# A change to a kernel

A Trainium2 kernel in raw Bass. Each change is traced through the code before it is run; then its result is given, and at the end why.

## The inputs

From the reference program:

~~~python
D_MODEL = 1024
BATCH = 1
SEQ = 256
DEPTH = 2
CHUNK = 64
N_A_LAYERS = DEPTH // 2
N_B_LAYERS = DEPTH - N_A_LAYERS
RWKV_HEAD = 64
RWKV_HEADS = D_MODEL // RWKV_HEAD
DECAY_LORA = 64
A_LORA = 64
GATE_LORA = 160
LNX_EPS = 64e-5
DA_HEAD_DIM = 64
DA_HEADS = D_MODEL // (2 * DA_HEAD_DIM)
DA_V_DIM = 2 * DA_HEAD_DIM
ROPE_DIM = DA_HEAD_DIM // 4
ROPE_THETA = 500000.0
Q_BLOCK = 128
SUBLN_EPS = 1e-5
D_FF = ((8 * D_MODEL + 3 * 256 - 1) // (3 * 256)) * 256
NORM_EPS = 1e-6
DEPTH_2 = 1
GRID_W = 64
CTX_LEN = 256
HG_DIM = 128
HG_WIDTH = D_MODEL // 2
HG_HEADS = HG_WIDTH // HG_DIM
MLP_WIDTH = D_MODEL - HG_WIDTH
MLP_HEADS = 4
MLP_DIM = MLP_WIDTH // MLP_HEADS
MLP_CHUNK = 128
SCAN_CHUNK = 32
MIX_WIDTH = HG_WIDTH + MLP_WIDTH
PROJ_WIDTH = 5 * HG_WIDTH + 2 * MLP_WIDTH
D_FF_2 = 2816
CONV_W = 3
EPS = 1e-6
_drawn_inputs = setup_inputs
def setup_inputs(seed=0):
    out = dict(first_inputs(seed))
    for name, value in second_inputs(seed + 1).items():
        if name != "x":
            out[name + "_2"] = value
    return out
def setup_inputs(seed=0):
    import zlib
    import numpy as np
    out = dict(_drawn_inputs(seed))
    spreads = {}
    factors = {'rw_w1': 3.411,
     'rw_w2': 3.428,
     'rw_lnx_w': 4.044,
     'kv_g': 3.62,
     'k_norm_g': 5.536,
     'da_q_norm_g': 5.339,
     'da_lam_q2': 3.422,
     'da_subln_g': 5.789,
     'ctx_2': 8.0,
     'c_ctx_2': 8.0,
     'b_ada_2': 3.47,
     'norm_mix_2': 2.689,
     'norm_ffn_2': 2.844,
     'hg_norm_2': 6.037,
     'sgu_norm_g_2': 4.995,
     'sgu_norm_b_2': 8.0,
     'b_spatial_2': 5.621,
     'conv_b_2': 8.0}
    for name, (base, spread) in spreads.items():
        noise = np.random.default_rng([zlib.crc32(name.encode()), seed]).standard_normal(out[name].shape)
        drawn = base * np.exp(spread * noise) if base else spread * noise
        out[name] = __import__('jax').numpy.asarray(drawn.astype(out[name].dtype))
    for name, factor in factors.items():
        out[name] = (out[name] * factor).astype(out[name].dtype)
    return out
~~~

## The kernel

This version passes the check below. Parts that the changes do not touch are left out, as marked.

~~~python
import concourse.bass as bass
from concourse import mybir
from contextlib import ExitStack
import math
import numpy as np
F32 = mybir.dt.float32
F32R = mybir.dt.float32r
I32 = mybir.dt.int32
ALU = mybir.AluOpType
ACT = mybir.ActivationFunctionType
AXX = mybir.AxisListType.X
P = 128
D = 1024
KT = D // P
S = 256
TT = S // P
CH = 64
FF = 2816
FT = FF // P
# ... lines 20 to 34 left out
NBANK = 8
# ... lines 36 to 78 left out
def stream():
    out = []
    def wide(stage, n, name=None, first=0):
        out.extend((stage, i, half, "wide", W_AT[name or stage][0] + first + i) for i in range(n) for half in range(2))
    def ffn(n):
        for c in range(PAIR_N):
            out.extend((f"gu{n}", c, half, "wide", W_AT[f"gu{n}"][0] + c) for half in range(2))
            if c >= LAG:
                out.append((f"dn{n}", c - LAG, 0, "down", PAIR_N * n + c - LAG))
        out.extend((f"dn{n}", c, 0, "down", PAIR_N * n + c) for c in range(PAIR_N - LAG, PAIR_N))
    wide("k", 2)
    wide("lora1", 1)
    for stage, i, half in (("v", 0, 0), ("v", 0, 1), ("r", 0, 0), ("v", 1, 0), ("v", 1, 1), ("r", 0, 1), ("r", 1, 0), ("r", 1, 1)):
# ... lines 92 to 113 left out
    if stage in ("v", "av", "ctx") or (stage == "in" and i in IN_TOKENS):
        return KT // 2, 512
    return KT, S
def build(nc, wide, down, x_t, ctx_t, cols, cons, rows, w_sp, out):
    with ExitStack() as ctx:
        place_of = {}
        sbuf_at = [(nc.sbuf_base + 63) // 64 * 64]
        def sb(name, shape, dt=F32):
            place_of[name] = sbuf_at[0]
            sbuf_at[0] += (math.prod(shape[1:]) * 4 + 63) // 64 * 64
            return nc.alloc_sbuf_tensor_at(name, shape, dt, offset=place_of[name])
# ... lines 125 to 127 left out
        def sem(name):
            if name not in sems:
                sems[name] = ctx.enter_context(nc.semaphore(name))
            return sems[name]
        ring = sb("ring", [P, RING, HALF])
        high = sb("high", [P, HIGHS, HALF], F32R)
        resid = sb("resid", [P, KT, S])
        col = sb("col", [P, NCOL])
# ... lines 136 to 141 stand in the diff
        part = [rounded(f"part{i}", f"buf{i}", [P, KT, S]) for i in range(12)]
        banks = [ctx.enter_context(nc.psum_tensor(f"bank{i}", [P, 512], F32)) for i in range(NBANK)]
        def pcol(name, i=0, n=1):
            return col[:, COL_AT[name][0] + i:COL_AT[name][0] + i + n]
# ... lines 146 to 149 left out
        def piece(t, j):
            return flat(t)[:, 512 * j:512 * (j + 1)]
# ... lines 152 to 155 left out
        ident = const("ident")
        jobs = {}
        uses = [0] * NBANK
        turn = {}
        def place_at(key, b):
            jobs[key] = (b, uses[b])
            uses[b] += 1
        def place(key, among=tuple(range(NBANK))):
            turn[among] = turn.get(among, -1) + 1
            place_at(key, among[turn[among] % len(among)])
# ... lines 166 to 170 left out
        def unit_job(stage, i, half, key):
            unit_end[UNIT_NO[(stage, i, half)]] = key
        def plan_proj(name):
            for c in range(2):
                for j in range(2):
                    place((name, 2 * c + j))
                    unit_job(name, c, j, (name, 2 * c + j))
        def plan_tokens(stage, c, keys, among=tuple(range(NBANK))):
# ... lines 179 to 204 left out
        for cb in range(KT):
# ... lines 206 to 242 left out
        place_at(("yc", 3), 4)
        place_at(("yvar", 3), 5)
# ... lines 245 to 258 stand in the diff
                place((n, j), among)
        plan_tokens("av", 1, [("av", 2), ("av", 3)], (2, 3))
# ... lines 261 to 278 left out
                for j in range(3):
                    place(("aosum", j), HEAD_BANKS)
# ... lines 281 to 287 stand in the diff
        def plan_in(d, half):
            if d in IN_TOKENS:
# ... lines 290 to 329 left out
        free = [sem(f"bank_free{b}") for b in range(NBANK)]
        slot_full = [sem(f"slot_full{r}") for r in range(RING)]
        def bank_of(key):
            return banks[jobs[key][0]]
        def wait_full(eng, key):
            b, use = jobs[key]
            eng.wait_ge(full[b], use + 1)
        def wait_freed(eng, key):
            b, use = jobs[key]
            eng.wait_ge(free[b], use + 1)
# ... lines 340 to 353 left out
            def go(self, ins):
                self.n += 1
                ins.then_inc(self.sem, 1)
# ... lines 357 to 361 left out
        def spread(ap, shape):
            return ap.unsqueeze(1).to_broadcast(shape)
# ... lines 364 to 374 left out
        def value_of(name):
            return buf[LOW_BUF[name]]
        def low_of(name):
            return part[LOW_BUF[name]]
        def high_of(name):
            return part[HIGH_BUF[name]]
        def part_value(name, j):
            return 4 * SPLITS.index(name) + j + 1
# ... lines 383 to 397 left out
        NORM_SQ = [buf[4], buf[9], buf[9], buf[9], buf[10], buf[9], buf[10], buf[9]]
        ak_t, aq_t, ao_t = buf[4], buf[6], buf[9]
        k_sq, q_sq, ao_sq = buf[7], buf[9], buf[3]
        av_tok = buf[5][:, :, :].rearrange("p (t a) b -> p t (a b)", t=TT)
        turn_t = buf[8]
        prob = buf[7][:, :, :].rearrange("p (w i q) n -> p w i (q n)", w=2, i=2)
        Q_COLS = [slice(0, P), slice(P, 3 * P)]
        prob_t = buf[8][:, :, :].rearrange("p (w a) n -> p w (a n)", w=2)
        def act_value(f):
            return buf[2][:, f % ACTS, :]
        def act_low(f):
            return part[2][:, f % ACTS, :]
        def act_high(f):
            return part[5][:, f % ACTS, :]
        def wait_act_slot(eng, n, f):
            if f >= ACTS:
# ... lines 414 to 419 stand in the diff
        f_c = work[:, 0, :, :].rearrange("p (d t) n -> p d t n", d=2)
        v_c = work[:, 1, 0:2, :]
        k_c = buf[10][:, :, :].rearrange("p (d t a) n -> p d t (a n)", d=2, t=TT)
# ... lines 423 to 436 left out
        gain = tiny[:, 112:136]
# ... lines 438 to 441 left out
        sums = tiny[:, 176:184].rearrange("p (w n) -> p w n", w=2)
        lam_t = tiny[:, 184:186]
        neg_lam = tiny[:, 186:187]
# ... lines 445 to 450 stand in the diff
        HG_SCALE = float(P) ** -0.5
        def ada_w(c, half):
            return flat(buf[(9 if c < ADA_BOTH else 3) + half]).rearrange("p (e n) -> p e n", n=D)
        silu_row = flat(buf[7]).rearrange("p (c n) -> p c n", c=2)
        def load_c(eng, n):
            at = ROW_AT["c"][0]
            eng.dma_start(silu_row[:, 0:n, :].rearrange("p c n -> p (c n)"), rows[0:1, at:at + n * D].partition_broadcast(P)).then_inc(sem("c_in"), 16)
        def load_x(eng, j):
            eng.dma_start(resid[:, 2 * j:2 * j + 2, :], x_t[:, 2 * j:2 * j + 2, :]).then_inc(sem(f"x_in{j}"), 16)
        with nc.Block() as block:
            @block.sync
            def _(sp):
# ... lines 463 to 468 left out
                for u, (stage, i, half, which, at) in enumerate(UNITS):
# ... lines 470 to 476 left out
                    if which == "down":
                        src = down[at].rearrange("p (k n) -> p k n", n=n)
                    elif n == S:
                        src = wide[at].rearrange("p (k n) -> p k n", k=KT)[:, :, n * half:n * (half + 1)]
                    else:
                        src = wide[at][:, k * n * half:k * n * (half + 1)].rearrange("p (k n) -> p k n", n=n)
                    sp.dma_start(unit_views(u)[0], src).then_inc(slot_full[u % RING], 16)
                for t in range(KT):
                    sp.wait_ge(sem("out_ready"), t + 1)
                    sp.dma_start(out[:, t, :], resid[:, t, :]).then_inc(sem("out_done"), 16)
                sp.wait_ge(sem("out_done"), 16 * KT)
            @block.tensor
            def _(pe):
                mm = nc.tensor.matmul
                def open_bank(key):
                    b, use = jobs[key]
                    if use > 0:
                        pe.wait_ge(free[b], use)
                    return banks[b]
                def close(ins, key):
                    ins.then_inc(full[jobs[key][0]], 1)
                def arrived(stage, i, half):
                    u = UNIT_NO[(stage, i, half)]
                    pe.wait_ge(sem("unit_low"), u + 1)
                    if stage in SHARED:
                        pe.wait_ge(sem("unit_low_rest"), FT * SHARED.index(stage) + 2 * i + half + 1)
# ... lines 503 to 510 left out
                def wait_part(name, kt):
                    pe.wait_ge(sem("part_low"), part_value(name, kt // 2))
                def norm(n):
                    bank = open_bank(("norm", n))
                    for kt in range(KT):
                        if kt % 2 == 0:
                            pe.wait_ge(sem("norm_sq"), 4 * n + kt // 2 + 1)
                        last = mm(bank[:, 0:S], const("ones"), NORM_SQ[n][:, kt, :], start=kt == 0, stop=kt == KT - 1)
                    close(last, ("norm", n))
# ... lines 520 to 525 left out
                def unit_columns(bank, w, x, first):
# ... lines 527 to 529 left out
                    for kt in range(KT):
                        wait_part(x, kt)
                        for half in range(2):
# ... lines 533 to 544 stand in the diff
                        if not half:
                            for t in range(TT):
                                open_bank(keys[t])
# ... lines 548 to 563 left out
                def gate_up(n, c):
                    for i in range(2):
                        w = arrived(f"gu{n}", c, i)
# ... lines 567 to 572 stand in the diff
                    mm(bank, wh, act_high(f), start=f == 0 and cb % 2 == 0, stop=False, skip_group_check=True)
                    mm(bank, wh, act_low(f), start=False, stop=False, skip_group_check=True)
                    return mm(bank, wl, act_high(f), start=False, stop=f == FT - 1, skip_group_check=True)
                def down_pair(n, c):
# ... lines 577 to 580 left out
                    for f in (2 * c, 2 * c + 1):
                        pe.wait_ge(sem("act_ready"), FT * n + f + 1)
# ... lines 583 to 585 left out
                def feed_forward(n, after_gate=lambda c: None, after_first=lambda: None):
# ... lines 587 to 592 left out
                    for cb in range(KT):
                        if cb == 1:
                            after_first()
                        for f in range(FT - 2 * LAG, FT):
                            if cb == 0:
                                pe.wait_ge(sem("act_ready"), FT * n + f + 1)
# ... lines 599 to 609 left out
                for i, (c0, m, src) in enumerate([(0, 64, 1), (64, 64, 2), (128, 128, 3), (256, 32, 3)]):
                    bank = open_bank(("l1", i))
                    for kt in range(KT):
                        pe.wait_ge(sem("mix_in"), 4 * (src - 1) + kt // 2 + 1)
# ... lines 614 to 690 left out
                for p, pair in enumerate(PAIRS):
# ... lines 692 to 755 left out
                    for what in ("q0", "sa0", "st", "q1", "sa1", "yt"):
                        for g in pair:
# ... lines 758 to 791 left out
                            else:
                                for hd in range(2):
                                    o = hd * CH
                                    for c in range(2):
                                        dst = bank[o:o + CH, c * P:(c + 1) * P]
# ... lines 797 to 809 left out
                for i in (1, 2):
                    o_tiles(i, range(0, 6))
# ... lines 812 to 827 stand in the diff
                tokens("av", 1, [("av", 2), ("av", 3)], "hkv", False)
                def scores_of(h):
# ... lines 830 to 847 left out
                def context(pieces):
                    for d, half, t in pieces:
# ... lines 850 to 852 left out
                        for k in range(KT // 2):
                            kt = KT // 2 * half + k
                            wait_part("hc", kt)
                            last = split_mm(bank[:, :], tile_of("hc", kt, slice(t * P, (t + 1) * P)), [z[:, k, :] for z in w], kt == 0, kt == KT - 1)
# ... lines 857 to 867 left out
                for i in range(4):
                    wait_freed(pe, ("av", i))
# ... lines 870 to 880 left out
                            sum_heads(j)
# ... lines 882 to 888 stand in the diff
                        for d in range(2):
# ... lines 890 to 973 left out
                for j in range(2):
                    bank = open_bank(("go", j))
                    for i in range(2):
                        h = 2 * j + i
                        dst = bank[:, i * S:(i + 1) * S]
# ... lines 979 to 998 left out
            def _(eng):
# ... lines 1000 to 1004 left out
                def release(ins, key):
                    ins.then_inc(free[jobs[key][0]], 1)
                def split_to(n):
                    while done[0] < min(n, len(UNITS)):
                        u = done[0]
                        done[0] += 1
                        if UNITS[u][0] == "lora1":
                            eng.wait_ge(sem("unit_high"), u)
                            eng.sem_inc(sem("unit_high"), 1)
# ... lines 1014 to 1018 left out
                        act_(hi, raw, ACT.Copy).then_inc(sem("unit_high"), 1)
                def ahead(stage, i, half):
                    split_to(UNIT_NO[(stage, i, half)] + HIGHS + 1)
                def part_of(name, j):
                    eng.wait_ge(sem("part_raw"), part_value(name, j))
                    act_(piece(high_of(name), j), piece(value_of(name), j), ACT.Copy).then_inc(sem("part_high"), 1)
                def parts(name):
                    for j in range(4):
# ... lines 1027 to 1037 stand in the diff
                    root(n)
                def proj_out(name, dst):
                    for j in range(4):
# ... lines 1041 to 1051 stand in the diff
                    for key, dst in jobs_out:
                        wait_full(eng, key)
                        release(act_(dst, bank_of(key)[:, :], ACT.Ln, scale=1.0 / n, bias=eps), key)
                    for key, dst in jobs_out:
# ... lines 1056 to 1071 stand in the diff
                            between(f // 2)
                            if f // 2 >= LAG:
                                ahead(f"dn{n}", f // 2 - LAG, 0)
                def down(n, norm_no):
# ... lines 1076 to 1083 stand in the diff
                for j in (0, 1):
                    load_x(eng, j)
# ... lines 1086 to 1121 left out
                def key_square(p):
                    eng.wait_ge(sem("kk_ready"), p + 1)
                    act_(piece(b_t, p), piece(kk_t, p), ACT.Square).then_inc(sem("kk_sq"), 1)
# ... lines 1125 to 1167 left out
                for p, pair in enumerate(PAIRS):
# ... lines 1169 to 1207 left out
                    for what in ("q0", "sa0", "q1", "sa1", "yt"):
                        for g in pair:
                            key = (what, g)
                            wait_full(eng, key)
                            if what == "yt":
                                dst, src = y_t[:, g, :], bank_of(key)[:, 0:S]
                            else:
                                i = {"q0": 0, "sa0": 1, "q1": 3}.get(what)
                                dst = work[:, g % 2, 3, 0:P] if i is None else work[:, g % 2, 0, i * P:(i + 1) * P]
                                src = bank_of(key)[:, 0:P]
# ... lines 1218 to 1230 left out
                y_square(3)
                part_of("y", 2)
# ... lines 1233 to 1248 stand in the diff
                def silu_of(n):
                    eng.wait_ge(sem("c_in"), 16 * (3 - n))
                    act_(silu_row[:, 0:n, :], silu_row[:, 0:n, :], ACT.Silu).then_inc(sem("silu_c"), 1)
                def context_norm(c):
                    if c == 0:
                        silu_of(2)
                    if c == 9:
                        eng.wait_ge(sem("ctx_in"), 16)
                        eng.wait_ge(sem("ada_done"), 2 * ADA_BOTH)
                        for j in range(4):
# ... lines 1259 to 1283 stand in the diff
                    wait_freed(eng, ("ao", 2 * j))
                    wait_freed(eng, ("ao", 2 * j + 1))
                    act_(piece(ao_sq, j), piece(ao_t, j), ACT.Square).then_inc(sem("ao_sq"), 1)
# ... lines 1287 to 1291 left out
                def exps(h):
# ... lines 1293 to 1295 left out
                    for i in range(2):
                        key = ("s", h, i)
                        for qt in range(2):
                            n = 2 * qt + i
                            ins = act_(prob[:, h % 2, i, Q_COLS[qt]], bank_of(key)[:, Q_COLS[qt]], ACT.Exp, scale=ISS,
                                       bias=mx[:, h % 2, n:n + 1], accum_out=sums[:, h % 2, n:n + 1])
# ... lines 1302 to 1324 left out
                part_of("ao", 1)
                part_of("ao", 2)
# ... lines 1327 to 1334 stand in the diff
                    if c == 0:
                        silu_of(1)
                    if c == 1:
# ... lines 1338 to 1340 left out
                        act_(ck, cf, ACT.Sigmoid, scale=-1.0).then_inc(sem("gate_k"), 1)
                        eng.wait_ge(sem("gate_abs"), 1)
                        own.step(act_(c_log, c_log, ACT.Exp, scale=-1.0))
                        act_(c_log, c_log, ACT.Ln, bias=one_col).then_inc(sem("gate_log1p"), 1)
# ... lines 1345 to 1410 left out
                    act_(gate_tmp(f), gate_tmp(f), ACT.Gelu).then_inc(sem("gate"), 1)
                for f in range(FT):
# ... lines 1413 to 1419 left out
                    act_(gate_tmp(f), bank_of(key)[:, S:2 * S], ACT.Identity, scale=pcol("conv_w", 9 * f + TAPS.index((1, 1))),
                         bias=pcol("conv_b", f)).then_inc(sem("tap_in"), 1)
# ... lines 1422 to 1485 left out
            def _(eng):
# ... lines 1487 to 1489 left out
                def release(ins, key):
                    ins.then_inc(free[jobs[key][0]], 1)
                def split_to(n):
                    while done[0] < min(n, len(UNITS)):
                        u = done[0]
                        done[0] += 1
                        if UNITS[u][0] == "lora1":
                            eng.wait_ge(sem("unit_low"), u)
                            eng.sem_inc(sem("unit_low"), 1)
# ... lines 1499 to 1503 left out
                        v.tensor_tensor(low, raw, hi.bitcast(F32), ALU.subtract).then_inc(sem("unit_low"), 1)
                def ahead(stage, i, half):
                    split_to(UNIT_NO[(stage, i, half)] + HIGHS + 1)
                def low_piece(name, j):
                    eng.wait_ge(sem("part_high"), part_value(name, j))
                    v.tensor_tensor(piece(low_of(name), j), piece(value_of(name), j), piece(high_of(name), j).bitcast(F32), ALU.subtract).then_inc(sem("part_low"), 1)
# ... lines 1510 to 1512 left out
                def emit(ins, kt):
                    if kt % 2:
                        ins.then_inc(sem("part_raw"), 1)
                    else:
# ... lines 1517 to 1543 stand in the diff
                    for c in range(PAIR_N - LAG, PAIR_N):
                        ahead(f"dn{n}", c, 0)
                def plain_add(cb, bank):
                    return v.tensor_tensor(resid[:, cb, :], resid[:, cb, :], bank, ALU.add)
                def gated(n, f, cols):
                    key = ("gu", n, f)
# ... lines 1550 to 1564 stand in the diff
                sq = NORM_SQ[0]
                eng.wait_ge(sem("norm_sq"), 2)
                own.go(v.tensor_tensor(piece(sq, 0), piece(sq, 0), piece(sq, 1), ALU.add))
# ... lines 1568 to 1570 left out
                v.tensor_tensor(sq[:, 0, :], sq[:, 0, :], sq[:, 1, :], ALU.add).then_inc(sem("x_squares"), 1)
# ... lines 1572 to 1575 left out
                def shifted(j):
                    two = slice(2 * j, 2 * j + 2)
# ... lines 1578 to 1621 left out
                eng.wait_ge(sem("part_raw"), part_value("mix4", 3))
# ... lines 1623 to 1627 left out
                def keys_raw(p):
                    for kt in of_pair(p):
                        ins = v.tensor_scalar(kk_t[:, kt, :], k_t[:, kt, :], pcol("k_k", kt), None, ALU.mult)
# ... lines 1631 to 1644 left out
                def decay_ends(p):
                    own.settle()
                    two = slice(2 * p, 2 * p + 2)
# ... lines 1648 to 1695 left out
                    v.tensor_tensor(piece(y_t, j), piece(y_t, j), piece(g_t, j), ALU.mult).then_inc(sem("part_raw"), 1)
# ... lines 1697 to 1720 left out
                for p, pair in enumerate(PAIRS):
# ... lines 1722 to 1789 left out
                    elif p == 3:
# ... lines 1791 to 1794 left out
                        low_piece("y", 1)
                        gate_out(3)
# ... lines 1797 to 1803 stand in the diff
                    eng.wait_ge(sem("silu_c"), 1 if c < ADA_BOTH else 2)
                    for e in range(2):
# ... lines 1806 to 1809 left out
                    eng.sem_inc(sem("ada_done"), 1)
                def modulation_out(c, n):
                    at = 4 * c
                    m = 2 if c < ADA_BOTH else 1
                    own.step(v.tensor_tensor(ada[:, at:at + 4 * n, 0:m], ada[:, at:at + 4 * n, 0:m],
                                             pcol("b_ada", at, 4 * n).unsqueeze(2).to_broadcast([P, 4 * n, m]), ALU.add))
# ... lines 1816 to 1825 stand in the diff
                        own.settle()
                        for kt in (2 * j, 2 * j + 1):
                            emit(v.tensor_scalar(value_of(name)[:, kt, :], value_of(name)[:, kt, :], ada[:, 8 * part + kt, which:which + 1], None,
                                                 ALU.add), kt)
                    low_piece(name, 3)
# ... lines 1831 to 1853 stand in the diff
                    eng.wait_ge(sem("head_root"), 4 * i + 4)
                    v.scalar_tensor_tensor(flat(z), flat(z), pcol(("k_norm", "q_norm")[i]), flat(rs), ALU.mult, ALU.mult)\
# ... lines 1856 to 1862 left out
                def rope_keys():
# ... lines 1864 to 1868 left out
                    v.tensor_tensor(flat(ak_t), flat(ak_t), flat(turn_t), ALU.add).then_inc(sem("roped"), 1)
                    eng.wait_ge(sem("roped"), 1)
                def rope_queries(j):
# ... lines 1872 to 1875 left out
                    v.tensor_tensor(piece(aq_t, j), piece(aq_t, j), piece(turn_t, j), ALU.add).then_inc(sem("roped"), 1)
# ... lines 1877 to 1940 left out
                low_piece("ao", 1)
                low_piece("ao", 2)
# ... lines 1943 to 1949 stand in the diff
                        modulation(f - 2 + 2 * ADA_BOTH)
# ... lines 1951 to 1956 left out
                    if c == 2:
                        eng.wait_ge(sem("gate_log1p"), 1)
                        eng.wait_ge(sem("gate_k"), 1)
                        v.scalar_tensor_tensor(cf, cf, 0.0, c_log, ALU.min, ALU.subtract).then_inc(sem("ctx_log"), 1)
                    if c == 6:
                        for d in range(2):
# ... lines 1963 to 1969 stand in the diff
                down_resid(1, plain_add)
                norm_root(5)
                modulated(resid, "hx", 0, 0, 0)
# ... lines 1973 to 1975 left out
                for d in (1, 2):
# ... lines 1977 to 1981 left out
                    ins = v.scalar_tensor_tensor(reach_q[:, four, :], q_x, HG_SCALE, f_x[:, four, :], ALU.mult, ALU.mult)
                    own.go(ins) if d == 1 else ins.then_inc(sem("reach_ready"), 1)
                    if d == 1:
                        ahead("in", d, 1)
                v.tensor_tensor(k_sum, reach_k[:, 0:4, :], reach_k[:, 4:8, :], ALU.add).then_inc(sem("diag_ready"), 1)
# ... lines 1987 to 2042 left out
                def spatial_out():
                    for j in range(2):
                        key = ("z", j)
                        wait_full(eng, key)
                        for i in range(2):
                            h = 2 * j + i
                            dst = mix_t[:, h, :].rearrange("p (t n) -> p t n", t=TT)
                            ins = v.tensor_tensor(dst, bank_of(key)[:, i * S:(i + 1) * S].rearrange("p (t n) -> p t n", t=TT),
# ... lines 2051 to 2055 left out
                        v.tensor_tensor(piece(mix_t, j), piece(mix_t, j), piece(u_x, j), ALU.mult).then_inc(sem("part_raw"), 1)
# ... lines 2057 to 2092 left out
                    v.tensor_tensor(piece(mix_t, 2 + j), piece(o_t, j), piece(gate_x, j), ALU.mult).then_inc(sem("part_raw"), 1)
# ... lines 2094 to 2217 left out
~~~

## The check

Each version is built for the chip and then run in the instruction-level simulator with its race detector on. The run must end, and the outputs must be finite and agree with the reference within bounds. A version can fail by a data race, a semaphore race, a deadlock, NaN or inf, wrong values, a read of memory that it has not written, or a refusal by the build. The simulator fills memory that was never written with NaN and refuses most reads of bytes that still belong to an earlier tile.

## Change 1, to the kernel above

~~~diff
--- before.py
+++ after.py
@@ -136,6 +136,7 @@
         con = sb("con", [P, NCON])
         buf = [sb(f"buf{i}", [P, KT, S]) for i in range(12)]
         rstd = sb("rstd", [P, S])
+        rstd_c = sb("rstd_c", [P, S])
         tiny = sb("tiny", [P, 640])
         work = sb("work", [P, 2, 4, 512])
         ring_r = rounded("ring_r", "ring", [P, RING, HALF])
@@ -245,14 +246,19 @@
         for i in range(4):
             place_at(("o", i), (6, 7, 0, 1)[i])
             unit_job("o", i // 2, i % 2, ("o", i))
-        place(("norm", 1))
+        place_at(("norm", 1), 0)
         plan_ffn(0, lambda c: [("norm", 2)] if c == 10 else ())
+        place(("ak", 0))
         place(("norm", 3))
-        plan_proj("ak")
+        for i in range(1, 4):
+            place(("ak", i))
+        for i in range(4):
+            unit_job("ak", i // 2, i % 2, ("ak", i))
         plan_proj("aq")
         for n in ("aksum", "aqsum"):
             for j in range(4):
                 place((n, j))
+        place(("root_turned", 0))
         plan_tokens("av", 0, [("av", 0), ("av", 1)])
         for n, among in (("akrot", (0, 1, 2, 3)), ("aqrot", (6, 7, 4, 5))):
             for j in range(4):
@@ -281,7 +287,7 @@
         plan_ctx(CTX_PIECES[CTX_TAKEN[HEADS]:])
         place(("aosum", 3), VALUE_BANKS)
         plan_proj("awo")
-        place(("norm", 4))
+        place_at(("norm", 4), 0)
         plan_ffn(1, lambda c: [("csum", d, t) for d in range(2) for t in range(TT)] if c == 4 else
                  [("cstate", d) for d in range(2)] if c == 7 else ())
         place(("norm", 5))
@@ -414,6 +420,9 @@
                 wait_unit(eng, UNIT_NO[(f"dn{n}", (f - ACTS) // 2, 0)])
         def gate_tmp(f):
             return buf[8][:, f % 4, :]
+        def scaled(f):
+            return buf[8][:, 2 * (f % 4):2 * (f % 4) + 2, :]
+        GAINS = {"ffn0": "g_ffn0", "hkv": "kv_g", "hq": "g_mix1", "ffn1": "g_ffn1"}
         def grid(f):
             return buf[8][:, 4 + 2 * (f % 2):6 + 2 * (f % 2), :].rearrange("p a b -> p (a b)")[:, 0:6 * 66].rearrange("p (r c) -> p r c", c=66)
         ctx_r = buf[11]
@@ -445,6 +454,7 @@
         sub_col = tiny[:, 187:188]
         one_col, eps_norm, eps_lnx, eps_sub = (tiny[:, i:i + 1] for i in (188, 189, 190, 191))
         bn = tiny[:, 192:192 + 8 * 6].rearrange("p (a s) -> p a s", a=8)
+        root_tok = tiny[:, 104:106]
         bna = tiny[:, 240:256].rearrange("p (a s) -> p a s", a=8)
         lam_tmp = tiny[:, 256:384].rearrange("p (a n) -> p a n", a=2)
         ISS = CH ** -0.5
@@ -533,12 +543,14 @@
                             last = split_mm(bank[:, half * S:(half + 1) * S], [z[:, kt, half * P:(half + 1) * P] for z in w], tile_of(x, kt),
                                             kt + half == 0, kt == KT - 1, shared=True)
                     return last
-                def project(name, x):
+                def project(name, x, after_first=lambda: None):
                     for c in range(2):
                         for j in range(2):
                             w = arrived(name, c, j)
                             bank = open_bank((name, 2 * c + j))
                             close(unit_columns(bank, w, x, c + j == 0), (name, 2 * c + j))
+                            if c + j == 0:
+                                after_first()
                 def tokens(stage, i, keys, x, first, which=(0, 1)):
                     for half in which:
                         w = arrived(stage, i, half)
@@ -567,6 +579,8 @@
                         key = ("gu", n, 2 * c + i)
                         bank = open_bank(key)
                         close(unit_columns(bank, w, f"ffn{n}", c + i == 0), key)
+                        if c + i == 0 and n < 2:
+                            norm((1, 4)[n])
                 def down_tile(n, f, cb, w):
                     bank = banks[jobs[("dn", n, cb // 2)][0]][:, cb % 2 * S:(cb % 2 + 1) * S]
                     wl, wh = (z[:, f % 2, cb * P:(cb + 1) * P] for z in w)
@@ -812,16 +826,19 @@
                 for i in range(3):
                     o_tiles(i, range(6, KT))
                 o_tiles(3, range(0, KT))
-                norm(1)
                 def context_sums(c):
                     if c == 10:
                         norm(2)
                 feed_forward(0, context_sums)
-                norm(3)
-                project("ak", "hkv")
+                project("ak", "hkv", lambda: norm(3))
                 project("aq", "hq")
                 for i, name in enumerate(("aksum", "aqsum")):
                     sums_over(name, const("head_sum"), (k_sq, q_sq)[i], lambda j: pe.wait_ge(sem("head_sq"), 4 * i + j + 1))
+                bank = open_bank(("root_turned", 0))
+                pe.wait_ge(sem("norm_root"), 4)
+                for t in range(TT):
+                    last = nc.tensor.transpose(bank[:, t * P:(t + 1) * P], rstd[:, t * P:(t + 1) * P], ident)
+                close(last, ("root_turned", 0))
                 tokens("av", 0, [("av", 0), ("av", 1)], "hkv", False)
                 for i, name in enumerate(("akrot", "aqrot")):
                     sums_over(name, const("rope_swap"), (ak_t, aq_t)[i], lambda j: pe.wait_ge(sem("head_normed"), i + 1))
@@ -882,7 +899,6 @@
                 context(CTX_PIECES[CTX_TAKEN[HEADS]:])
                 sum_heads(3)
                 project("awo", "ao")
-                norm(4)
                 def context_states(c):
                     if c == 4:
                         pe.wait_ge(sem("ctx_log"), 1)
@@ -1027,11 +1043,15 @@
                         part_of(name, j)
                 def square(n, src, j):
                     act_(piece(NORM_SQ[n], j), piece(src, j), ACT.Square).then_inc(sem("norm_sq"), 1)
-                def root(n):
+                def root(n, dst=rstd):
                     wait_full(eng, ("norm", n))
-                    act_(rstd[:, :], bank_of(("norm", n))[:, 0:S], ACT.Ln, scale=1.0 / D, bias=eps_norm).then_inc(free[jobs[("norm", n)][0]], 1)
+                    act_(dst[:, :], bank_of(("norm", n))[:, 0:S], ACT.Ln, scale=1.0 / D, bias=eps_norm).then_inc(free[jobs[("norm", n)][0]], 1)
                     wait_freed(eng, ("norm", n))
-                    act_(rstd[:, :], rstd[:, :], ACT.Exp, scale=-0.5).then_inc(sem("norm_root"), 1)
+                    act_(dst[:, :], dst[:, :], ACT.Exp, scale=-0.5).then_inc(sem("norm_root"), 1)
+                def gained_high(name, j):
+                    for kt in (2 * j, 2 * j + 1):
+                        ins = act_(high_of(name)[:, kt, :], resid[:, kt, :], ACT.Identity, scale=pcol(GAINS[name], kt))
+                        ins.then_inc(sem("part_high"), 1) if kt % 2 else own.go(ins)
                 def norm(n, src):
                     for j in range(4):
                         square(n, src, j)
@@ -1041,11 +1061,15 @@
                         wait_full(eng, (name, j))
                         release(act_(piece(dst, j), bank_of((name, j))[:, :], ACT.Copy), (name, j))
                         ahead(name, j // 2, j % 2)
-                def tokens_out(stage, c, keys, dst):
+                def tokens_out(stage, c, keys, dst, scale=lambda t: 1.0):
                     ahead(stage, c, 0)
                     for t in range(TT):
                         wait_full(eng, keys[t])
-                        release(act_(dst(t), bank_of(keys[t])[:, :], ACT.Copy), keys[t])
+                        if stage == "av":
+                            ins = act_(dst(t), bank_of(keys[t])[:, :], ACT.Identity, scale=scale(t))
+                        else:
+                            ins = act_(dst(t), bank_of(keys[t])[:, :], ACT.Copy)
+                        release(ins, keys[t])
                     ahead(stage, c, 1)
                 def rsqrt_of(jobs_out, n, eps, signal):
                     log_table()
@@ -1056,16 +1080,19 @@
                         wait_freed(eng, key)
                         act_(dst, dst, ACT.Exp, scale=-0.5).then_inc(sem(signal), 1)
                 def gate_high(n, f):
-                    wait_freed(eng, ("gu", n, f))
+                    if n < 2:
+                        eng.wait_ge(sem("act_raw"), FT * n + f + 1)
+                    else:
+                        wait_freed(eng, ("gu", n, f))
                     wait_act_slot(eng, n, f)
                     act_(act_high(f), act_value(f), ACT.Copy).then_inc(sem("act_high"), 1)
                 def ffn(n, between=lambda c: None):
                     for f in range(FT):
-                        key = ("gu", n, f)
-                        wait_full(eng, key)
-                        if f >= 4:
-                            wait_freed(eng, ("gu", n, f - 4))
-                        act_(gate_tmp(f), bank_of(key)[:, 0:S], ACT.Silu).then_inc(sem("gate"), 1)
+                        if f == 0:
+                            root((1, 4)[n])
+                        wait_freed(eng, ("gu", n, f))
+                        gate = scaled(f)[:, 0, :]
+                        act_(gate, gate, ACT.Silu).then_inc(sem("gate"), 1)
                         ahead(f"gu{n}", f // 2, f % 2)
                         gate_high(n, f)
                         if f % 2:
@@ -1076,8 +1103,11 @@
                     log_table()
                     for j in range(KT // 2):
                         wait_freed(eng, ("dn", n, j))
+                        if n == 0:
+                            gained_high("hkv", j)
                         square(norm_no, resid, j)
-                    root(norm_no)
+                    if n:
+                        root(norm_no)
                     for c in range(PAIR_N - LAG, PAIR_N):
                         ahead(f"dn{n}", c, 0)
                 log_table()
@@ -1233,16 +1263,18 @@
                 y_log(3)
                 y_root(3)
                 part_of("y", 3)
-                def project_resid(name, norm_no):
+                def project_resid(name, norm_no, into=None):
                     log_table()
                     for j in range(4):
                         wait_freed(eng, (name, j))
+                        if into:
+                            gained_high(into, j)
                         square(norm_no, resid, j)
                         if j < 3:
                             ahead(name, j // 2, j % 2)
-                    root(norm_no)
-                project_resid("o", 1)
-                parts("ffn0")
+                    if not into:
+                        root(norm_no)
+                project_resid("o", 1, "ffn0")
                 ahead("o", 1, 1)
                 eng.dma_start(ctx_r[:, :, :], ctx_t).then_inc(sem("ctx_in"), 16)
                 load_c(eng, 2)
@@ -1259,25 +1291,26 @@
                             square(2, ctx_r, j)
                     if c == 10:
                         log_table()
-                        root(2)
+                        root(2, rstd_c)
                 ffn(0, context_norm)
                 parts("hc")
                 down(0, 3)
-                parts("hkv")
-                parts("hq")
+                for j in range(4):
+                    gained_high("hq", j)
+                root(3)
                 for name, dst, sq in (("ak", ak_t, k_sq), ("aq", aq_t, q_sq)):
-                    for j in range(5):
-                        if j < 4:
-                            wait_full(eng, (name, j))
-                            release(act_(piece(dst, j), bank_of((name, j))[:, :], ACT.Copy), (name, j))
-                            ahead(name, j // 2, j % 2)
-                        if j:
-                            wait_freed(eng, (name, j - 1))
-                            act_(piece(sq, j - 1), piece(dst, j - 1), ACT.Square).then_inc(sem("head_sq"), 1)
+                    for j in range(4):
+                        wait_freed(eng, (name, j))
+                        ahead(name, j // 2, j % 2)
+                        act_(piece(sq, j), piece(dst, j), ACT.Square).then_inc(sem("head_sq"), 1)
                 rsqrt_of([((name, j), piece(sq, j)) for name, sq in (("aksum", k_sq), ("aqsum", q_sq)) for j in range(4)],
                          CH, eps_norm, "head_root")
+                wait_full(eng, ("root_turned", 0))
+                release(act_(root_tok.unsqueeze(2), bank_of(("root_turned", 0))[:, 0:S].rearrange("p (t n) -> p t n", t=TT)[:, :, 0:1], ACT.Copy), ("root_turned", 0))
+                wait_freed(eng, ("root_turned", 0))
                 for c in range(2):
-                    tokens_out("av", c, [("av", 2 * c), ("av", 2 * c + 1)], lambda t: av_tok[:, t, 512 * c:512 * (c + 1)])
+                    tokens_out("av", c, [("av", 2 * c), ("av", 2 * c + 1)], lambda t: av_tok[:, t, 512 * c:512 * (c + 1)],
+                               lambda t: root_tok[:, t:t + 1])
                 eng.wait_ge(sem("lam_in"), 1)
                 act_(lam_t, lam_t, ACT.Exp).then_inc(sem("lam_exp"), 1)
                 def square_heads(j):
@@ -1327,8 +1360,7 @@
                 context_out(CTX_PIECES[CTX_TAKEN[HEADS]:])
                 root_heads([3])
                 part_of("ao", 3)
-                project_resid("awo", 4)
-                parts("ffn1")
+                project_resid("awo", 4, "ffn1")
                 ahead("awo", 1, 1)
                 load_c(eng, 1)
                 def context_gates(c):
@@ -1517,27 +1549,34 @@
                         own.go(ins)
                 def norm_root(n):
                     eng.wait_ge(sem("norm_root"), n + 1)
-                def norm_apply(src, name, gain_col):
-                    for kt in range(KT):
-                        emit(v.scalar_tensor_tensor(value_of(name)[:, kt, :], src[:, kt, :], gain_col(kt), rstd[:, :], ALU.mult, ALU.mult), kt)
-                        if kt % 2 and kt >= 3:
-                            low_piece(name, kt // 2 - 1)
-                    low_piece(name, 3)
-                def add_resid(name):
+                def gained_low(name, j):
+                    eng.sem_inc(sem("part_raw"), 1)
+                    eng.wait_ge(sem("part_high"), part_value(name, j))
+                    for kt in (2 * j, 2 * j + 1):
+                        ins = v.scalar_tensor_tensor(low_of(name)[:, kt, :], resid[:, kt, :], pcol(GAINS[name], kt), high_of(name)[:, kt, :].bitcast(F32),
+                                                     ALU.mult, ALU.subtract)
+                        ins.then_inc(sem("part_low"), 1) if kt % 2 else own.go(ins)
+                def add_resid(name, into):
                     for j in range(4):
                         key = (name, j)
                         wait_full(eng, key)
                         release(v.tensor_tensor(piece(resid, j), piece(resid, j), bank_of(key)[:, :], ALU.add), key)
+                        if j in (1, 2):
+                            gained_low(into, j - 1)
                         if j < 3:
                             ahead(name, j // 2, j % 2)
+                    gained_low(into, 2)
+                    gained_low(into, 3)
                     for j in range(4):
                         wait_freed(eng, (name, j))
-                def down_resid(n, add):
+                def down_resid(n, add, after=lambda j: None):
                     for cb in range(KT):
                         key = ("dn", n, cb // 2)
                         wait_full(eng, key)
                         ins = add(cb, bank_of(key)[:, cb % 2 * S:(cb % 2 + 1) * S])
                         release(ins, key) if cb % 2 else own.go(ins)
+                        if cb % 2:
+                            after(cb // 2)
                     for j in range(KT // 2):
                         wait_freed(eng, ("dn", n, j))
                 def down_ahead(n):
@@ -1550,15 +1589,25 @@
                     eng.wait_ge(sem("gate"), FT * n + f + 1)
                     wait_act_slot(eng, n, f)
                     release(v.tensor_tensor(act_value(f), gate_tmp(f), bank_of(key)[:, cols], ALU.mult), key)
-                def ffn(n, gname, between=lambda c: None):
+                def scale_both(n, f):
+                    key = ("gu", n, f)
+                    wait_full(eng, key)
+                    release(v.tensor_tensor(scaled(f), bank_of(key)[:, :].rearrange("p (a n) -> p a n", a=2), spread(rstd[:, :], [P, 2, S]), ALU.mult), key)
+                def gated_scaled(n, f):
+                    eng.wait_ge(sem("gate"), FT * n + f + 1)
+                    wait_act_slot(eng, n, f)
+                    v.tensor_tensor(act_value(f), scaled(f)[:, 0, :], scaled(f)[:, 1, :], ALU.mult).then_inc(sem("act_raw"), 1)
+                def ffn(n, between=lambda c: None):
                     norm_root((1, 4)[n])
-                    norm_apply(resid, f"ffn{n}", lambda kt: pcol(gname, kt))
                     for f in range(FT):
+                        scale_both(n, f)
+                        if f >= 1:
+                            gated_scaled(n, f - 1)
                         ahead(f"gu{n}", f // 2, f % 2)
-                        gated(n, f, slice(S, 2 * S))
                         between(f)
                         if f % 2 and f // 2 >= LAG:
                             ahead(f"dn{n}", f // 2 - LAG, 0)
+                    gated_scaled(n, FT - 1)
                 for ap, value in ((one_col, 1.0), (eps_lnx, LNX_EPS), (eps_sub, SUBLN_EPS)):
                     own.go(v.memset(ap, value))
                 v.memset(eps_norm, NORM_EPS).then_inc(sem("eps_ready"), 1)
@@ -1797,7 +1846,7 @@
                         low_piece("y", 2)
                 y_out(3)
                 low_piece("y", 3)
-                add_resid("o")
+                add_resid("o", "ffn0")
                 def modulation(n):
                     c, half = n // 2, n % 2
                     eng.wait_ge(sem(f"ada_in{half}"), 16 * (c + 1))
@@ -1816,10 +1865,10 @@
                 def gain_of(i, which, part, g):
                     own.step(v.scalar_tensor_tensor(gain[:, 8 * i:8 * i + 8].unsqueeze(2), ada[:, 8 * part:8 * part + 8, which:which + 1], 1.0,
                                                     pcol(g, 0, 8).unsqueeze(2), ALU.add, ALU.mult))
-                def modulated(src, name, i, which, part):
+                def modulated(src, name, i, which, part, root=rstd):
                     for j in range(4):
                         for kt in (2 * j, 2 * j + 1):
-                            own.go(v.scalar_tensor_tensor(value_of(name)[:, kt, :], src[:, kt, :], gain[:, 8 * i + kt:8 * i + kt + 1], rstd[:, :],
+                            own.go(v.scalar_tensor_tensor(value_of(name)[:, kt, :], src[:, kt, :], gain[:, 8 * i + kt:8 * i + kt + 1], root[:, :],
                                                           ALU.mult, ALU.mult))
                         if j:
                             low_piece(name, j - 1)
@@ -1831,23 +1880,27 @@
                 def side0(f):
                     if f % 2 == 0 and 0 <= f // 2 - 1 < 2 * ADA_BOTH:
                         modulation(f // 2 - 1)
-                ffn(0, "g_ffn0", side0)
+                ffn(0, side0)
                 modulation_out(0, ADA_BOTH)
                 gain_of(2, 1, 1, "norm_mix")
                 norm_root(2)
-                modulated(ctx_r, "hc", 2, 1, 0)
-                down_resid(0, plain_add)
-                norm_root(3)
-                norm_apply(resid, "hkv", lambda kt: pcol("kv_g", kt))
+                modulated(ctx_r, "hc", 2, 1, 0, rstd_c)
+                down_resid(0, plain_add, lambda j: gained_low("hkv", j - 1) if j else None)
+                gained_low("hkv", 3)
                 down_ahead(0)
-                norm_apply(resid, "hq", lambda kt: pcol("g_mix1", kt))
+                for j in range(4):
+                    gained_low("hq", j)
                 eng.wait_ge(sem("lam_rows_in"), 16)
                 lam4 = prow("lam").rearrange("p (a b n) -> p a b n", a=2, b=2)
                 own.step(v.tensor_tensor(lam_tmp, lam4[:, :, 0, :], lam4[:, :, 1, :], ALU.mult))
                 v.tensor_reduce(lam_t, lam_tmp, AXX, ALU.add).then_inc(sem("lam_in"), 1)
                 own.go(v.tensor_scalar(sub_col, pcol("subln"), 1.0 - LAM_INIT, None, ALU.mult))
-                for name in ("ak", "aq"):
+                norm_root(3)
+                for name, dst in (("ak", ak_t), ("aq", aq_t)):
                     for j in range(4):
+                        wait_full(eng, (name, j))
+                        two = dst[:, 2 * j:2 * j + 2, :]
+                        release(v.tensor_tensor(two, bank_of((name, j))[:, :].rearrange("p (a n) -> p a n", a=2), spread(rstd[:, :], [P, 2, S]), ALU.mult), (name, j))
                         ahead(name, j // 2, j % 2)
                 def head_norm(i):
                     z, rs = (ak_t, aq_t)[i], (k_sq, q_sq)[i]
@@ -1943,7 +1996,7 @@
                 scale_heads(3)
                 ahead("ctx", 2, 1)
                 low_piece("ao", 3)
-                add_resid("awo")
+                add_resid("awo", "ffn1")
                 def side1(f):
                     c = f // 2 if f % 2 else -1
                     if 0 <= f - 2 < 2 * (ADA_ALL - ADA_BOTH):
@@ -1963,7 +2016,7 @@
                             for t in range(TT):
                                 wait_freed(eng, ("csum", d, t))
                         v.tensor_tensor(ck, ck, cf, ALU.mult).then_inc(sem("ctx_k"), 1)
-                ffn(1, "g_ffn1", side1)
+                ffn(1, side1)
                 modulation_out(ADA_BOTH, ADA_ALL - ADA_BOTH)
                 gain_of(0, 0, 1, "norm_mix")
                 gain_of(1, 0, 4, "norm_ffn")
~~~

### Trace

1. Hunks in order:
 - `rstd_c`, 1 KiB per partition.
 - Plan: `("norm", 1)` and `("norm", 4)` fixed on bank 0; `("norm", 3)` placed after `("ak", 0)`; new job `("root_turned", 0)`.
 - `scaled(f)` pairs over all of `buf[8]`, and `GAINS`.
 - `root_tok = tiny[:, 104:106]`.
 - PE: `project` takes `after_first`; `norm(1)`/`norm(4)` move behind the first gate/up tile and `norm(3)` behind `ak` 0; two transposes of `rstd`.
 - ACT: `root(n, dst)`, `gained_high`, scaled `av` eviction, `gate_high` on `act_raw`, in-place Silu, `root` moved into `ffn`, squares of `ak`/`aq` after DVE's eviction.
 - DVE: `gained_low`, `scale_both`, `gated_scaled`, scaled `ak`/`aq` eviction, `rstd_c` for `hc`.

2. Space and `tiny`. RING, HIGHS, NCON and NCOL are left out, so the total cannot be formed; growth is 1 KiB. Columns 104:106 lie below `gain` at 112; the names around lines 423 to 441 are left out, so an overlap is neither shown nor excluded.

3. Bank order around `norm(1)`. PE now does gu 0, `norm(1)`, gu 1, while the plan lists the norm before `plan_ffn`. If gu 0 were on bank 0, `pe.wait_ge(free[b], use)` would wait for a norm not yet issued. The gu bank set is left out. If bank 0 belongs to the `dn` jobs, the norm opens after `o` 2 is freed, `root(1)` frees it, and `dn` opens later. The explicit 0 replaces a rotating choice; no printed line puts gu 0 there. Open, not a shown fault.
 For `ak`, the plan order ak0, norm3, ak1.. equals PE's order through `after_first`. `root_turned` is planned after `aqsum` and opened there. Removing norm 1 from the rotation and adding `root_turned` leaves the turn count at `av` unchanged. Closes.

4. Does moving `root(1)` deadlock? ACT at f = 0 waits for norm 1 full, which needs PE's gu 0, which needs ffn0's four parts and unit gu(0,0). Parts: ACT's `gained_high` for all j runs in `project_resid`, before `root`. DVE's `gained_low` runs in `add_resid`: j=1 gives piece 0, j=2 piece 1, then 2 and 3. None waits on the norm. Unit: DVE's last `ahead` there is ("o",1,0), splitting through that unit + HIGHS. If gu(0,0) follows o(1,1) it is two units on, so HIGHS of at least 2 is needed. ACT calls `ahead("o", 1, 1)` as well. HIGHS is left out; the tensor `high` has that many slots and a value of 1 would be no double buffer.

5. The one-step lag in the ffn loop. DVE at f: `scale_both(f)`, `gated_scaled(f-1)`, `ahead`. ACT at f: waits gu f freed, Silu, `ahead(gu f)`, then `gate_high` waits `act_raw` FT*n+f+1, given only in DVE's f+1 after gu f+1 is full.
 - f=0: DVE scales 0 and runs `ahead(gu 0,0)`; ACT Silus 0 and runs its `ahead` before blocking; PE does gu 1; DVE scales 1, gates 0; act_raw 1. Released.
 - f=2c+1: between gu(c,1), unit U, and gu(c+1,0), unit U+2, stands dn(c−LAG), unit U+1. ACT's `ahead(gu c,1)` covers through U+HIGHS before its blocking wait, and DVE's in that iteration too. ACT's later `ahead(dn…)` is therefore not needed first when HIGHS is at least 2. That dn reads activations to 2(c−LAG)+1, at most 2c−1 with LAG at least 1, finished by then.
 - f=21: no gu 22 exists; the trailing `gated_scaled(n, FT - 1)` gives act_raw 22. Closes.

6. `buf[8]` slots: f%4 gives pairs 0:2, 2:4, 4:6, 6:8. At f=4 DVE overwrites pair 0. Its last accesses are ACT's Silu 0, covered by `gate` ≥ 1 before `gated_scaled(0)`, and that DVE read itself, issued in iteration 1. That DVE read is ordered before the overwrite through `act_raw` → ACT → `gate`, which DVE waits for again before `gated_scaled(1)`. The read after the write here (`scaled(f)[:,1,:]`) passes through free → ACT → `gate`, which is such a chain. The upper half is newly used; `grid` uses it only in the third ffn, and `turn_t`/`prob_t` come after ffn 0. A scratch use in the left-out body of `modulation` cannot be excluded.

7. `rstd` lifetimes. Root 2 now writes `rstd_c`, and `modulated(..., rstd_c)` reads that. Root 3 comes after all `dn` jobs are freed, which DVE does after its last `scale_both`. Root 4 comes after `awo`, long after the `ak`/`aq` evictions and the transposes. `norm_root` counts 2, 3, 4, 5 keep their order; PE's `norm_root` ≥ 4 means root 3. Closes.

8. Norm squares now live longer. NORM_SQ[1] is `buf[9]`, also `ada_w` for early c. The first weight load's guard is left out; a wait on `norm_root` would still be safe. ACT's squares for norm 2 wait `ada_done`. NORM_SQ[4] is `buf[10]`, also `k_c`: ACT writes `ck` at c == 1, after `root(4)` at f = 0 waited the norm's full count. NORM_SQ[3] is `buf[9]`, also `q_sq`, written after `root(3)`. Closes where printed. The `ctx_r` and `c` DMAs move ahead of the root, but follow the wait on every `o` job, hence on PE's reads of y.

9. Parts written earlier than before. `gained_high("ffn0", 0)` runs once o 0 is freed while PE still reads y for o 3; `gained_high("hkv", 0)` once dn 0 is freed while PE reads `part[2]` and `part[5]` for later cb. This is a race if LOW_BUF/HIGH_BUF put ffn0 on y's buffers, ffn1 on ao's, or hkv on 2 or 5. Buffer 5 is excluded for hkv: `av_tok` is written there while `av` 1 still reads hkv. For the rest the tables are left out.

10. `gained_low` counts. `sem_inc(part_raw)` runs at DVE's sequencer; the previous part_raw increments came from pieces whose `low_piece` already waited part_high, so no unordered increment remains. It adds 4 per name, and part_high gets one per pair from ACT in the SPLITS order ffn0, hc, hkv, hq. The RAW on `resid` goes through free → ACT → part_high. Even kt uses `own.go`, and the odd kt signals, on a FIFO engine. Closes.

11. Values and legality. (g·x)W·rstd equals (g·x·rstd)W per token column. For `av`, tokens are partitions: `rstd` rows are alike, so a transposed column is the per-token factor, and `act_(root_tok…)` takes column 0 of each 128-block. `wait_freed(root_turned)` precedes its read as scale. `scale_both` has one PSUM input, a 512-column bank and fp32 output; the [P,1] scales are legal.

12. The printed chains close. The riskiest new accesses are the early part writes of step 9, then the bank 0 choice of step 3; neither has a printed line that makes it fail. The riskiest visible wait, ACT's `act_raw`, closes by `ahead(f"gu{n}", f // 2, f % 2)` preceding it. The forecast is a pass, with a race or a deadlock as the remaining risk.

Verdict before the run: it passes the check (chance of passing: 64 in 100).

### Result

The version deadlocked.

~~~text
DeadlockException: Deadlock detected!
simulate(): machine quiescent with 14 timeline(s) still parked — deadlock:
  Core 0: DVE waits for ACT, ACT waits for DVE.
  Core 0: DVE is stuck at I-12627 (TensorTensor, kernel.py:1536): unit_high (Sem163) is 27 and must be >= 28. ACT I-10377 (Activation, kernel.py:1035) would add 1, but comes 2 instructions after I-10374, where ACT is stuck; 129 more instructions would add to it.
  Core 0: ACT is stuck at I-10374 (Activation, kernel.py:1088): act_raw (Sem178) is 5 and must be >= 6. DVE I-12631 (TensorTensor, ker
~~~

## Trying a fix

DVE, at the `split_to` subtraction (I-12627), needs `unit_high` 28 and sees 27; ACT, at `gate_high` (I-10374), needs `act_raw` 6 and sees 5. So ACT is at f = 5. DVE has run `gated_scaled(n, 4)` in its own iteration 5 and is in that iteration's `ahead(f"dn{n}", f // 2 - LAG, 0)`. ACT makes the missing high split two instructions later, in its `ahead` for the same dn unit, after `gate_high(n, f)`. The added `act_raw` wait there needs DVE's `gated_scaled(n, 5)`, which is in iteration 6. With DVE's lag kept, the repair must put nothing that DVE's iteration f may need behind ACT's `act_raw` wait for f. `between` stands behind it too and likely frees the `csum` banks. Moving `gate_high` last on ACT mends both and keeps DVE's lag.

~~~diff
--- before.py
+++ after.py
@@ -1095,9 +1095,9 @@
                         act_(gate, gate, ACT.Silu).then_inc(sem("gate"), 1)
                         ahead(f"gu{n}", f // 2, f % 2)
-                        gate_high(n, f)
                         if f % 2:
                             between(f // 2)
                             if f // 2 >= LAG:
                                 ahead(f"dn{n}", f // 2 - LAG, 0)
+                        gate_high(n, f)
                 def down(n, norm_no):
                     log_table()
~~~

ACT now makes the dn split before waiting for `act_raw`, so DVE can finish iteration f and gate f in the next one. PE's down pair at c reads activations only to 2(c - LAG) + 1, whose `gate_high` calls come earlier, so the moved split should not wait on itself. No count or space changes. The remaining risk is a fault hidden so far: early part writes over buffers still read, an overlap in `tiny`, or a wait in the left-out `between` bodies. Chance of passing: 66 in 100.

The patched version passed the check.

The simulator found no deadlock, no race and no value outside the bounds; the patched version was not run on a chip. The patch cures the fault and keeps the one-trip lag. On odd f the high copy now stands behind `between` and the dn split. Putting DVE's dn `ahead` after the `gated_scaled` that follows it, the trailing one at f = 21, would also take that wait out of the cycle; whether such a version passes was not tried. That `between` frees the `csum` banks, and where PE calls its down pairs, are guesses at left-out lines; the move of `between` was not tested alone.

## Why change 1 failed

The rule is that of any semaphore wait between two in-order engines: what an engine waits for must not stand, on the other engine, behind a wait that only the first engine's later instructions satisfy. Before the change, `gate_high` waited for gu f to be freed, which DVE's `gated` did before its dn `ahead` in the same trip.

A chip would likely hang too (not run): the Trainium skill's hang page lists unsatisfiable semaphore waits, and its tensor-engine page calls ACT and DVE strict FIFO.

The trace in hindsight. Step 5 went wrong. It traced the right wait, then wrote "ACT's later `ahead(dn…)` is therefore not needed first when HIGHS is at least 2". It asked only whether the units PE needs next, dn(c−LAG) and gu(c+1,0), were already split and whether that dn's activations were finished. It did not ask what DVE's own dn `ahead` needs of ACT. HIGHS does not matter there: the dn call reaches one unit beyond the gu call on both engines.

Writing out one odd trip with the dn branch taken, on both engines, would have shown the cycle. The step's last trip is false as well: at f = 21 the trailing `gated_scaled(n, FT - 1)` stands behind the dn `ahead` of that DVE trip, and ACT's matching `ahead` stands behind its wait for the last `act_raw`. Step 12 repeats the error by closing the `act_raw` wait with the gu `ahead`.

The risks left open in steps 3 and 9 are in lines the patched version keeps, and it passed.

To carry over. When a change delays a producer by one loop trip, list everything that engine does between the old and the new place, including its waits inside splitting helpers, and check that none of those waits needs, directly or through another engine, something that the consumer does only after it blocks on the delayed signal.
